# A change to a kernel

A Trainium2 kernel in Tile. Each change is traced through the code before it is run; then its result is given, and at the end why.

## The inputs

From the reference program:

~~~python
D_MODEL = 1024
BATCH = 1
SEQ = 1024
DEPTH = 1
CHUNK = 64
MIX_WIDTH = D_MODEL
ATTN_WIDTH = MIX_WIDTH // 2
N_HEADS = 8
HEAD_DIM = ATTN_WIDTH // N_HEADS
POOL_WIDTH = MIX_WIDTH - ATTN_WIDTH
POOL_WINDOWS = (2, 4, 8, 16)
N_POOL_GROUPS = len(POOL_WINDOWS)
POOL_GROUP = POOL_WIDTH // N_POOL_GROUPS
IN_WIDTH = 3 * ATTN_WIDTH + N_HEADS + POOL_WIDTH
D_FF = -(-(8 * D_MODEL) // (3 * 256)) * 256
Q_BLOCK = 128
EPS = 1e-6
kernel_name = "fox_pool_hybrid_block"
_drawn_inputs = setup_inputs
def setup_inputs(seed: int = 0) -> dict:
    key = jax.random.key(seed)
    ks = jax.random.split(key, 13)
    f32 = jnp.float32
    nrm = lambda k, shape, scale: jax.random.normal(k, shape, f32) * scale
    return {
        "x": jax.random.normal(ks[0], (BATCH, SEQ, D_MODEL), f32),
        "norm1_g": 1.0 + nrm(ks[1], (DEPTH, D_MODEL), 0.05),
        "w_in": nrm(ks[2], (DEPTH, D_MODEL, IN_WIDTH), D_MODEL ** -0.5),
        "b_forget": 2.0 + nrm(ks[3], (DEPTH, N_HEADS), 0.5),
        "w_pool": nrm(ks[4], (DEPTH, N_POOL_GROUPS, POOL_GROUP, POOL_GROUP), POOL_GROUP ** -0.5),
        "pool_scale": 1.0 + nrm(ks[5], (DEPTH, POOL_WIDTH), 0.1),
        "w_out": nrm(ks[6], (DEPTH, MIX_WIDTH, D_MODEL), MIX_WIDTH ** -0.5),
        "norm2_g": 1.0 + nrm(ks[7], (DEPTH, D_MODEL), 0.05),
        "w_gate": nrm(ks[8], (DEPTH, D_MODEL, D_FF), D_MODEL ** -0.5),
        "w_up": nrm(ks[9], (DEPTH, D_MODEL, D_FF), D_MODEL ** -0.5),
        "w_down": nrm(ks[10], (DEPTH, D_FF, D_MODEL), D_FF ** -0.5),
        "final_g": 1.0 + nrm(ks[11], (D_MODEL,), 0.05),
    }
def setup_inputs(seed=0):
    import zlib
    import numpy as np
    out = dict(_drawn_inputs(seed))
    spreads = {}
    factors = {}
    for name, (base, spread) in spreads.items():
        noise = np.random.default_rng([zlib.crc32(name.encode()), seed]).standard_normal(out[name].shape)
        drawn = base * np.exp(spread * noise) if base else spread * noise
        out[name] = __import__('jax').numpy.asarray(drawn.astype(out[name].dtype))
    for name, factor in factors.items():
        out[name] = (out[name] * factor).astype(out[name].dtype)
    return out
~~~

## The kernel

This version passes the check below. Parts that the changes do not touch are left out, as marked.

~~~python
from contextlib import ExitStack, contextmanager
import concourse.bass as bass
import concourse.tile as tile
from concourse import mybir
from concourse.masks import make_identity
from concourse._compat import with_exitstack
F32 = mybir.dt.float32
R = mybir.dt.float32r
AF = mybir.ActivationFunctionType
ALU = mybir.AluOpType
PSUM = bass.MemoryType.PSUM
DRAM = bass.MemoryType.DRAM
P = 128
S = 1024
D = 1024
NT = S // P
ND = D // P
H = 8
HD = 64
# ... lines 20 to 27 left out
NG = NF // 2
EPS = 1e-6
BIG = 1e38
# ... lines 31 to 53 left out
):
    nc = tc.nc
    xf, of = x[0], out[0]
# ... lines 57 to 64 left out
    dram = ctx.enter_context(tc.tile_pool(name="dram", bufs=1, space=DRAM))
    wpool = ctx.enter_context(pool("wpool", "right"))
# ... lines 67 to 74 left out
    def bank(name, tag, bufs, n=1):
        shape = [P, 512] if n == 1 else [P, n, 512]
        return ps_pool[1].tile(shape, F32, tag=tag, bufs=bufs, name=name)
# ... lines 78 to 83 left out
    nc.gpsimd.affine_select(
# ... lines 85 to 88 left out
        fill=BIG,
# ... lines 90 to 100 left out
    def split(hi, lo, src, eng=nc.vector):
        mark["hi"] = nc.scalar.activation(out=hi, in_=src, func=AF.Copy)
        return eng.tensor_tensor(out=lo, in0=src, in1=f32(hi), op=ALU.subtract)
# ... lines 104 to 111 left out
    def rms_rows(pl, src, gb, dst, name, spare=False, junk=None):
# ... lines 113 to 134 left out
    def mm3(ps, lh, ll, rh, rl, start, stop, read_open=False):
        kw = dict(skip_group_check=read_open)
        nc.tensor.matmul(ps, lh, rh, start=start, stop=False, **kw)
        nc.tensor.matmul(ps, lh, rl, start=False, stop=False, **kw)
        mark["mm"] = nc.tensor.matmul(ps, ll, rh, start=False, stop=stop, **kw)
    def wsplit(pl, src, name, tags=("wh", "wl"), nb=2, eng=nc.vector):
        wr = wpool.tile([P, 1024], F32, tag="wr", bufs=2, name=f"r_{name}")
# ... lines 142 to 151 left out
    def page_tiles(to, name):
        pl, tags, nb = to[0], to[1] if len(to) > 1 else ("wh", "wl"), to[2] if len(to) > 2 else 2
        if len(tags) == 1:
            both = pl.tile([P, 2, 1024], R, tag=tags[0], bufs=nb, name=f"hl_{name}")
            return both[:, 0, :], both[:, 1, :]
        return tuple(pl.tile([P, 1024], R, tag=t, bufs=nb, name=f"{x}_{name}") for x, t in zip("hl", tags))
# ... lines 158 to 168 left out
    def vsplit(ps, tt, p0):
        for k in range(2):
            src = ps[:, k * P : (k + 1) * P].rearrange("p (h e) -> p h e", e=HD)
# ... lines 172 to 176 left out
    with pool("early", "right") as ep:
# ... lines 178 to 204 left out
        for tt in range(2, NT):
# ... lines 206 to 250 left out
        def spread_norm(tt, rstd):
            for hs, spread in zip(HALVES, spreads):
                ins = nc.vector.scalar_tensor_tensor(
# ... lines 254 to 257 left out
        def row_rms(tt, before=()):
# ... lines 259 to 262 left out
        def first_rows():
# ... lines 264 to 269 left out
            with behind(mark["gcol"]):
                square = nc.vector.tensor_tensor_reduce(
                    out=junk[:, h1], in0=x0[:, h1], in1=x0[:, h1], scale=1.0 / D, scalar=EPS,
                    op0=ALU.mult, op1=ALU.add, accum_out=sums[1],
                )
            rstd = ep.tile([P, 1], F32, tag="rstd", bufs=4, name="rstd_a0")
            with behind(square):
                nc.vector.tensor_tensor(out=sums[0], in0=sums[0], in1=sums[1], op=ALU.add)
# ... lines 278 to 302 left out
        for tt in range(NT):
            xn = xts[tt]
            if tt > 1:
# ... lines 306 to 313 left out
                if tt == SPREAD_ROWS - 1:
                    for hs, spread in zip(HALVES, spreads):
                        nc.scalar.activation(out=gb[:, hs], in_=spread, func=AF.Copy)
            copies.append(transpose_split(xn, hTh, hTl, tt, f"a{tt}", ("t", 4)) if tt else None)
            ts = slice(tt * P, (tt + 1) * P)
            ps = bank(f"v01_{tt}", "s", 4)
            terms = [(c, k) for c in range(ND) for k in ("hh", "hl", "lh")] if tt else FIRST_ROW
            for n, (c, k) in enumerate(terms):
                nc.tensor.matmul(
                    ps[:, :VF], (hTl if k == "lh" else hTh)[:, c, ts], (wvl if k == "hl" else wvh)[:, c, :],
# ... lines 324 to 326 left out
            nc.vector.tensor_tensor(out=fl[:, tt, :], in0=ps[:, VW:VF], in1=bfb, op=ALU.add)
        with tc.issue_after(mark["rstd"].ins):
            nc.gpsimd.dma_start(out=pscale, in_=pool_scale[0].rearrange("(g p) -> p g", p=P))
        def ft(name):
            return ep.tile([P, NT, H], F32, name=name)
        fa, fe, fz, fz2, fs, fm = (ft(n) for n in ("fa", "fe", "fz", "fz2", "fs", "fm"))
# ... lines 333 to 335 left out
        nc.vector.tensor_scalar(out=fz2, in0=fe, scalar1=2.0, scalar2=None, op0=ALU.add)
# ... lines 337 to 339 left out
        nc.vector.tensor_scalar(
            out=fs, in0=fz2, scalar1=1.0 / 17, scalar2=1.0 / 15, op0=ALU.mult, op1=ALU.add
        )
        for n in range(13, 0, -2):
            nc.vector.tensor_tensor(out=fs, in0=fs, in1=fz2, op=ALU.mult)
            nc.vector.tensor_scalar(out=fs, in0=fs, scalar1=1.0 / n, scalar2=None, op0=ALU.add)
        nc.vector.tensor_tensor(out=fs, in0=fs, in1=fz, op=ALU.mult)
        nc.vector.tensor_scalar(out=fm, in0=fl, scalar1=0.0, scalar2=None, op0=ALU.min)
        nc.vector.scalar_tensor_tensor(
            out=fs, in0=fs, scalar=-2.0, in1=fm, op0=ALU.mult, op1=ALU.add
        )
        def decay():
            lfT = []
            for a in range(2):
                lfT.append(bank(f"lf{a}", "t", 4))
                for tt in range(4):
                    nc.tensor.transpose(lfT[a][0:H, tt * P : (tt + 1) * P], fs[:, 4 * a + tt, :], ident)
            def row(name, dt=F32):
                return ep.tile([P, S], dt, tag="x", bufs=4, name=name)[0:H, :]
# ... lines 359 to 363 left out
            for a in range(2):
                nc.vector.tensor_tensor_scan(
                    cc[:, a * 512 : (a + 1) * 512], lfT[a][0:H, :], zero,
                    0.0 if a == 0 else cc[:, 511:512], ALU.add, ALU.add,
                )
            split(chl[0], chl[1], cc)
            for n in range(2):
                chl.append(row(("nhi", "nlo")[n], R))
                nc.scalar.activation(out=chl[2 + n], in_=f32(chl[n]), func=AF.Copy, scale=-1.0)
            rows = [one, one, f32(chl[2]), f32(chl[3]), f32(chl[0]), f32(chl[1]), one, one]
            for n, row in enumerate(rows):
                (nc.sync if row is one else nc.gpsimd).dma_start(out=augd[:, n, :], in_=row)
        def mix(g):
            (ph, pl), (wph, wpl) = phl[g], wps[g]
            for tb in range(2):
                ts = slice(tb * 512, (tb + 1) * 512)
                ps = bank(f"m{g}_{tb}", *(("s", 4) if g > 1 else rotate("tp", 2)))
                mm3(ps, wph, wpl, ph[:, ts], pl[:, ts], True, True)
                if g > 1:
                    mo = e2(f"mo{g}_{tb}")[:, 0:512]
                else:
                    mo = ap_.tile([P, 512], F32, tag="th", bufs=4, name=f"mo{g}_{tb}")
                nc.scalar.activation(out=mo, in_=ps, func=AF.Copy, scale=pscale[:, g : g + 1])
                nc.sync.dma_start(out=mixd[NPAIR + g, :, ts], in_=mo)
        us, pfs, phl, wps = {}, {}, {}, {}
        def group_project(g, mid=None):
            with tc.issue_after(copies[NT - 1 if g < 3 else NT - 3].ins):
                wh, wl = wsplit(wpool, w_in_r[:, :, U0 + g * P : U0 + (g + 1) * P], f"u{g}", eng=nc.gpsimd)
# ... lines 392 to 396 left out
            with tc.issue_after(copies[NT - 1].ins):
                split(*wps[g], wpr, nc.gpsimd)
            u = us[g] = e2(f"u{g}")
            nc.vector.memset(u[:, 0:HALO], 0.0)
            for tb in range(2):
                ts = slice(tb * 512, (tb + 1) * 512)
                ps = bank(f"u{g}_{tb}", "s", 4)
                for c in range(ND):
                    mm3(ps, wh[:, c, :], wl[:, c, :], hTh[:, c, ts], hTl[:, c, ts], c == 0, c == ND - 1)
                nc.scalar.activation(out=u[:, HALO + tb * 512 : HALO + (tb + 1) * 512], in_=ps, func=AF.Copy)
                if mid and tb == 0:
                    mid()
        def group_pool(g, eng):
            u, w = us[g], WINDOWS[g]
            prev, d = u, 1
            while d < w:
# ... lines 413 to 415 left out
                eng.tensor_tensor(
                    out=nxt[:, HALO:], in0=prev[:, HALO:], in1=prev[:, HALO - d : HALO + S - d], op=ALU.add
# ... lines 418 to 420 left out
            nc.vector.scalar_tensor_tensor(
                out=pf[:, HALO:S], in0=prev[:, 2 * HALO :], scalar=1.0 / w, in1=u[:, 2 * HALO :],
# ... lines 423 to 434 left out
        def group_split(g, tiles):
            phl[g] = [t[:, 0:S] for t in tiles]
            split(*phl[g], pfs[g][:, 0:S])
        def early_split(g):
            group_split(g, [e2(f"ph{g}", R), e2(f"pl{g}", R)])
        pf01 = vpool.tile([P, 2, S], F32, tag="vc", bufs=1, name="pf01")
# ... lines 441 to 446 left out
        group_project(0, lambda: mix(3))
        group_pool(1, nc.vector)
        early_split(2)
        mix(2)
# ... lines 451 to 456 left out
    late_g = pool("attn", "right")
    ap_ = late_g.__enter__()
    stacks = {}
    def stack(name, j):
        return ap_.tile([P, S], R, tag=f"st{j}", bufs=6, name=name)
    def project(p, between=None):
        wqk = {}
        for kind in range(2):
            c0 = kind * AW + PAIR[p] * P
            wqk[kind] = [chunk(t, P) for t in wsplit(wpool, w_in_r[:, :, c0 : c0 + P], f"qk{kind}_{p}")]
        for kind in range(2):
# ... lines 468 to 471 left out
            if staged:
                lows = wpool.tile([P, 2, 512], R, tag="wr", bufs=2, name=f"lo{kind}_{p}")
# ... lines 474 to 481 left out
            for tb in range(2):
                ts = slice(tb * 512, (tb + 1) * 512)
                ps = bank(f"qk{kind}_{p}_{tb}", "m", 2)
                for c in range(ND):
                    mm3(ps, wh[:, c, :], wl[:, c, :], hTh[:, c, ts], hTl[:, c, ts], c == 0, c == ND - 1)
                    if c < ND - 1:
                        yield
                hi = ap_.tile([P, 512], R, tag="hi", bufs=2, name=f"hi{kind}_{p}_{tb}")
                nc.scalar.activation(out=hi, in_=ps, func=AF.Copy, scale=sc)
                if staged:
                    nc.vector.scalar_tensor_tensor(
                        out=lows[:, tb, :], in0=ps, scalar=sc, in1=f32(hi), op0=ALU.mult, op1=ALU.subtract
                    )
                for j in range(2):
                    js = slice(j * HD, (j + 1) * HD)
                    upper, lower = one[j][HD : 2 * HD, ts], two[j][0:HD, ts]
                    nc.sync.dma_start(out=f32(one[j][0:HD, ts]), in_=f32(hi[js, :]))
                    nc.sync.dma_start(out=f32((lower, upper)[kind]), in_=f32(hi[js, :]))
# ... lines 500 to 502 left out
                    else:
                        nc.vector.scalar_tensor_tensor(
                            out=low, in0=ps[js, :], scalar=sc, in1=f32(hi[js, :]), op0=ALU.mult, op1=ALU.subtract
                        )
                yield
    def project_v23():
# ... lines 509 to 511 left out
        for a in range(2):
            hl = wsplit(
                wpool, w_in_r[:, a * 4 : (a + 1) * 4, V_THEN : V_THEN + VW], f"v23_{a}"
            )
            wv.append([chunk(t, VW) for t in hl])
        for tt in range(NT):
            ts = slice(tt * P, (tt + 1) * P)
            ps = bank(f"v23_{tt}", "m", 2)
            for c in range(ND):
                wh, wl = wv[c // 4]
                mm3(
                    ps[:, :VW], hTh[:, c, ts], hTl[:, c, ts], wh[:, c % 4, :], wl[:, c % 4, :],
# ... lines 524 to 530 left out
    def scores(h, i):
# ... lines 532 to 535 left out
        ts = slice(i * P, (i + 1) * P)
        pr = ap_.tile([P, n], F32, tag=f"pr{i}", bufs=1, name=f"p{h}_{i}")
        mn = 3e38
        pieces = -(-n // 512)
        for n0 in range(0, n, n // pieces):
            n1 = n0 + n // pieces
            z = bank(f"z{h}_{i}_{n0}", *rotate("z", 3))[:, : n1 - n0]
            nc.tensor.matmul(z, q1[:, ts], k1[:, n0:n1], start=True, stop=False)
            nc.tensor.matmul(z, q2[0 : HD + AUG, ts], k2[0 : HD + AUG, n0:n1], start=False, stop=True)
            now = ap_.tile([P, 1], F32, tag="mn", bufs=8, name=f"mn{h}_{i}_{n0}")
            nc.vector.tensor_tensor_reduce(
                out=pr[:, n0:n1], in0=z, in1=wmask[:, S - n + n0 : S - n + n1], scale=1.0, scalar=mn,
                op0=ALU.add, op1=ALU.min, accum_out=now,
            )
            mn = now
        rs = ap_.tile([P, 1], F32, tag="rs", bufs=4, name=f"rs{h}_{i}")
        nc.scalar.activation(out=pr[:, :n], in_=pr[:, :n], func=AF.Exp, scale=-1.0, bias=mn, accum_out=rs)
        rr = ap_.tile([P, 1], F32, tag="rr", bufs=4, name=f"rr{h}_{i}")
# ... lines 554 to 558 left out
    def turn(h, sb, pc):
        spare = (h, sb) == (H - 1, NSB - 1) and pc > 1
        tp = bank(f"tp{h}_{sb}_{pc}", *(rotate("z", 3) if spare else rotate("tp", 2)))
# ... lines 562 to 569 left out
        th = ap_.tile([P, 512], R, tag="th", bufs=4, name=f"th{h}_{sb}_{pc}")
        tl = ap_.tile([P, 512], R, tag="tl", bufs=4, name=f"tl{h}_{sb}_{pc}")
        nc.scalar.activation(out=th[:, :w], in_=tp[:, :w], func=AF.Copy)
        nc.vector.tensor_tensor(out=tl[:, :w], in0=tp[:, :w], in1=f32(th[:, :w]), op=ALU.subtract)
        return spans, th, tl
    def values(h, sb, po, piece):
        p, j = divmod(h, 2)
        spans, th, tl = piece
        for s, o, first in spans:
            wd = (2 - first) * P
            for part in (th, tl):
                mark["pv"] = nc.tensor.matmul(
                    po[:, first * P : 2 * P], vt[p][:, s, j, :], part[:, o : o + wd],
                    start=(s == 0 and part is th), stop=(s == 2 * sb + 1 and part is tl),
                )
    def combine(h, sb, po):
# ... lines 586 to 588 left out
        at = ap_.tile([P, 256], F32, tag="at", bufs=2, name=f"at{h}_{sb}")
        nc.scalar.activation(out=at[mine, :], in_=po[other, 0:256], func=AF.Copy)
        nc.vector.tensor_tensor(out=at[mine, :], in0=po[mine, 0:256], in1=at[mine, :], op=ALU.add)
        nc.sync.dma_start(out=mixd[p, mine, sb * 256 : (sb + 1) * 256], in_=at[mine, :])
    NSB = NT // 2
    jobs = [(h, sb) for h in range(H) for sb in range(NSB)]
    AHEAD = {0: [], 1: [], 2: [], 3: []}
    def job_steps(n):
# ... lines 597 to 603 left out
        po = bank(f"po{h}_{sb}", "po", 1)
        steps = []
        held = []
        def tr(pc):
            held.append(turn(h, sb, pc))
        def pv(pc):
            values(h, sb, po, held[pc])
# ... lines 611 to 617 left out
        while t_steps or z_steps:
            if t_steps:
                steps.append(t_steps.pop(0))
            k = -(-len(z_steps) // max(1, len(t_steps)))
            for _ in range(k if t_steps else len(z_steps)):
                steps.append(z_steps.pop(0))
# ... lines 624 to 626 left out
    def attend(p, fill, counts, drain=True, events={}):
        if p == 0:
            for t in [(0, 0), (0, 1)]:
                begun.add(t)
                scores(*t)
        done = 0
        total = sum(counts)
        for n in range(2 * NSB):
            for do in events.get(n, []):
                do()
            steps = job_steps(2 * NSB * p + n)
            quota = counts[n]
            given = 0
            for k, step in enumerate(steps):
                for f in step:
                    f()
                want = quota * (k + 1) // len(steps)
                while given < want and next(fill, StopIteration) is not StopIteration:
                    given += 1
        if drain:
            for _ in fill:
                pass
    for n, _ in enumerate(project(0)):
        if n in (1, 9):
            g = 1 if n == 1 else 0
            group_split(g, [stack(f"ph{g}", 0), stack(f"pl{g}", 1)])
        if n in (7, 15):
            mix(1 if n == 7 else 0)
    def both(*gens):
        for g in gens:
            yield from g
    def page_source(kind, c):
        row = (PAIR[c] if c < NPAIR else c) * P
        return mixd[c] if kind == "mix" else w_out[0, row : row + P, :]
    sumd = {(kind, i): dram.tile([P, 4, 512], F32, name=f"sumd_{kind}{i}") for kind in ("mix", "wo") for i in range(2)}
    rounds = [("wo", 0), ("wo", 1), ("mix", 0), ("mix", 1)]
    quarters = {}
    def quarter_load(r):
        kind, i = rounds[r]
        t = quarters[r] = vpool.tile([P, 4, 512], F32, tag="vc", bufs=1, name=f"quarters{r}")
        for k in range(2):
            dst = t[:, 2 * k : 2 * k + 2, :].rearrange("p a e -> p (a e)")
            nc.sync.dma_start(out=dst, in_=page_source(kind, NPAIR + 2 * k + i))
    def quarter_sums(r):
        q0, q1, q2, q3 = (quarters[r][:, n, :] for n in range(4))
        def go(out, in0, in1, op=ALU.subtract):
            nc.gpsimd.tensor_tensor(out=out, in0=in0, in1=in1, op=op)
        if rounds[r][0] == "mix":
            go(q3, q1, q3, ALU.add)
            go(q1, q0, q1)
            go(q0, q3, q0)
            go(q2, q2, q0)
        else:
            go(q0, q1, q0)
            go(q1, q3, q1)
            go(q3, q3, q0)
            go(q2, q2, q3)
    def quarter_store(r):
        nc.sync.dma_start(out=sumd[rounds[r]], in_=quarters[r])
    def side(job):
        r, k = divmod(job, 3)
        return [lambda: (quarter_load, quarter_sums, quarter_store)[k](r)]
    attend(0, project(1), [5, 4, 4, 3, 8, 6, 6, 0], events={n: side(n) for n in range(8)})
    attend(
        1, both(project(2), project_v23()), [10, 7, 6, 8, 10, 8, 12, 0], events={n: side(8 + n) for n in range(4)}
    )
    W, VB, VC = (wpool,), (vpool, ("vb",), 1), (vpool, ("vc",), 1)
    ST0, ST1 = (ap_, ("st0", "st0"), 6), (ap_, ("st1", "st1"), 6)
    raw_pages, operands = {}, {}
    QUARTER = dict(
        mix=dict(P1=(0, 0), P2=(1, 0), P4=(1, 1), P6=0, P7=1, P3=2, P5=3),
        wo=dict(P1=(0, 0), P2=(1, 0), P3=(1, 1), P5=0, P7=1, P4=2, P6=3),
    )
    def raw_page(kind, c):
        t = raw_pages[kind, c] = wpool.tile([P, 1024], F32, tag="wr", bufs=2, name=f"r_{kind}{c}")
        if not isinstance(c, str):
            nc.sync.dma_start(out=t, in_=page_source(kind, c))
            return
        at = QUARTER[kind][c]
        for i in range(2):
            if isinstance(at, int):
                src = sumd[kind, i][:, at, :]
            else:
                src = page_source(kind, NPAIR + 2 * at[0] + i)[:, at[1] * 512 : (at[1] + 1) * 512]
            nc.sync.dma_start(out=t[:, i * 512 : (i + 1) * 512], in_=src)
    def split_page(kind, c, to, eng):
        pages = operands[kind, c] = page_tiles(to, f"{kind}{c}")
# ... lines 714 to 722 stand in the diff
    xw = ctx.enter_context(pool("xw"))
    XW = (("r1", 2), ("r0", 2), ("s1", 1), ("s2", 1), ("s3", 1), ("s4", 1))
    def xw_tile(tag, name, shape=None):
        return xw.tile(list(shape or (P, dict(XW)[tag], 1024)), F32, tag=tag, bufs=1, name=name)
    def xw_rows(order, name):
        rows, left = {}, list(order)
        for tag, n in XW:
            t = xw_tile(tag, f"{name}_{tag}")
            for k in range(n):
                rows[left.pop(0)] = t[:, k, :]
        return rows
    x2 = xw_rows([tt for a in range(NT // 2) for tt in (a, a + NT // 2)], "x2")
    junk2 = xw.tile([P, D], mybir.dt.bfloat16, name="junk2")
    x2d = [dram.tile([P, D], F32, name=f"x2d{tt}") for tt in range(NT)]
    def x2_load(tt):
        nc.sync.dma_start(out=x2[tt], in_=xf[tt * P : (tt + 1) * P, :])
    op_g = pool("outp")
    op = op_g.__enter__()
    row_banks = [("m", 2)]
    row_count = [0]
    def rows2(lhs, rhs, tt, name):
        ts = slice(tt * P, (tt + 1) * P)
        for hf in range(2):
            hs = slice(hf * 512, (hf + 1) * 512)
            ps = bank(f"{name}_{tt}_{hf}", *row_banks[row_count[0] % len(row_banks)])
            row_count[0] += 1
            for n, ((lh, ll), (rh, rl)) in enumerate(zip(lhs, rhs)):
                mm3(ps, lh[:, ts], ll[:, ts], rh[:, hs], rl[:, hs], n == 0, n == len(lhs) - 1)
# ... lines 751 to 844 stand in the diff
    def mix_halves(c):
        raw = vpool.tile([P, 2, 1024], F32, tag="va", bufs=1, name=f"r_mix{c}")[:, 0, :]
        hi, lo = page(("wr", "wr"), f"mix{c}")
        halves = [slice(a * 512, (a + 1) * 512) for a in range(2)]
        for hs in halves:
            nc.sync.dma_start(out=raw[:, hs], in_=mixd[c][:, hs])
        for hs in halves:
            split(hi[:, hs], lo[:, hs], raw[:, hs])
        return hi, lo
    last["lhs"].append(mix_halves(3))
    gb2 = wmask
    nc.sync.dma_start(out=gb2, in_=norm2_g[0].partition_broadcast(P))
    def last_row(tt):
        for hf, _ in enumerate(rows2(last["lhs"], last["rhs"], tt, "o2")):
            hs = slice(hf * 512, (hf + 1) * 512)
            mark["store", tt, hf] = nc.sync.dma_start(out=x2d[tt][:, hs], in_=x2[tt][:, hs])
    normed = {}
    def norm2(tt):
        return rms_rows(stat, x2[tt], gb2, x2[tt], f"b{tt}", junk=junk2)
    def norm2_aside(tt):
        ss = stat.tile([P, 1], F32, tag="ss", bufs=4, name=f"ss_b{tt}")
        nc.scalar.activation(out=junk2, in_=x2[tt], func=AF.Square, accum_out=ss)
        rstd = inv_rms(stat, ss, f"b{tt}")
        normed[tt] = [wk_tile("h", 10, f"nx{tt}_{a}") for a in range(2)]
        for a, t in enumerate(normed[tt]):
            hs = slice(a * 512, (a + 1) * 512)
            ins = nc.vector.scalar_tensor_tensor(
                out=t, in0=x2[tt][:, hs], scalar=rstd, in1=gb2[:, hs], op0=ALU.mult, op1=ALU.mult
            )
        return ins
    next(fill)
# ... lines 876 to 881 stand in the diff
    blk_g = pool("blk", "right")
    blk = blk_g.__enter__()
    KEYS = ("b11", "b21", "t2", "t3", "t1", "b22", "t4")
    IN_V = dict(b22h="va", t4h="vb", t4l="vc")
    def blk_tile(key, shape, dt, name):
        pl, tag = (vpool, IN_V[key]) if key in IN_V else (blk, key)
        return pl.tile(shape, dt, tag=tag, bufs=1, name=name)
    wgu = [w[0].rearrange("(c p) f -> p c f", p=P) for w in (w_gate, w_up)]
    BANKS = dict(zip([(c, n) for c in ("c1", "c2", "c3") for n in range(2)], ("z0", "z1", "z2", "tp0", "tp1", "po")))
    tbank = {}
    TURNS = dict(zip(ORDER, ("c3", "c2", "c1", "c3", "c1", "c2", "c3")))
    def turn2(tt):
        for a in range(2):
            at = (BANKS[TURNS[tt], a], 1) if tt != ORDER[-1] else ("m", 2)
            z = tbank[tt, a] = bank(f"tr{a}_b{tt}", *at)
            row = normed[tt][a] if tt in normed else x2[tt][:, a * 512 : (a + 1) * 512]
            for c in range(4):
                cs = slice(c * P, (c + 1) * P)
                mark["turn", tt] = nc.tensor.transpose(z[:, cs], row[:, cs], ident)
    def place(key, a, src, eng):
        ts = slice(a * P, (a + 1) * P)
        hi, lo = (t[:, :, ts] for t in blocks[key])
        return split(hi, lo, src.rearrange("p (c t) -> p c t", t=P), eng)
    def upper_blocks(a):
        place("b11", a, tbank[a, 0], nc.vector)
        place("b21", a, tbank[a, 1], nc.vector)
        for n in range(2):
            nc.scalar.activation(out=x2[a][:, n * 512 : (n + 1) * 512], in_=tbank[a, n], func=AF.Copy)
    def lower_steps(b):
        a = b - NT // 2
        b12, b22 = tbank[b, 0], tbank[b, 1]
        t1, t4 = x2[a][:, 0:512], x2[a][:, 512:D]
        t2, t3 = x2[b][:, 0:512], x2[b][:, 512:D]
        eng = nc.vector if b in ORDER[-2:] else nc.gpsimd
        def sub(out, in0, in1):
            return lambda: nc.vector.tensor_tensor(out=out, in0=in0, in1=in1, op=ALU.subtract)
        def copied():
            nc.scalar.activation(out=t3, in_=b12, func=AF.Copy)
            return sub(t3, b22, t3)()
        def block(key, src, eng):
            return lambda: place(key, a, src, eng)
        return dict(
            t1=sub(t1, b12, t1), t2=sub(t2, b22, t1), t3=copied, t4=sub(t4, t4, t2),
            T1=block("t1", t1, eng), T2=block("t2", t2, eng), T3=block("t3", t3, eng), T4=block("t4", t4, eng),
            B=block("b22", b22, nc.vector),
# ... lines 927 to 931 left out
    def turned_blocks(tt):
        (upper_blocks if tt < NT // 2 else lower_blocks)(tt)
    FIRST = ("P1", "P2", "P6", "P5", "P7", "P3", "P4")
    PRODUCTS = ("P1", "P2", "P6", "P7", "P5", "P3", "P4")
    BLOCK = dict(P1="b11", P2="b21", P6="t2", P7="t3", P5="t1", P3="b22", P4="t4")
    BANK = dict(P1="c1", P6="c1", P5="c1", P3="c1", P2="c2", P7="c3", P4="c3")
    FRESH = ("P1", "P2", "P7")
    CLOSING = ("P2", "P3", "P4")
    pages = {}
    count = [0]
    banks = {}
    def gu_page(name, src, raw=None):
        n = count[0]
        count[0] += 1
        hi, lo = page((("wh", "wl"), ("wh", "wl"), ("wr", "wr"))[n % 3], name)
        h2, l2 = (t.rearrange("p (g e) -> p g e", g=2) for t in (hi, lo))
        if raw:
            r = vpool.tile([P, 2, 1024], F32, tag=raw, bufs=1, name=f"r_{name}")[:, :, 0:512]
            for g in range(2):
                nc.sync.dma_start(out=r[:, g, :].rearrange("p (c e) -> p c e", e=P), in_=src[g])
            src = r
        if isinstance(src, list):
            for g in range(2):
                mark["page"] = split(h2[:, g, :], l2[:, g, :], src[g])
        else:
            mark["page"] = split(h2, l2, src, nc.gpsimd if raw else nc.vector)
        return hi, lo
    def product(j, k, n, cs=range(ND // 2)):
        if k in FRESH and 0 in cs:
            banks[BANK[k], n] = bank(f"gu{j}_{k}{n}", BANKS[BANK[k], n], 1)
        ps = banks[BANK[k], n]
        bh, bl = blocks[BLOCK[k]]
        wh, wl = pages[j, k]
        for c in cs:
            ws = slice(n * 512 + c * P, n * 512 + (c + 1) * P)
            mm3(
                ps, wh[:, ws], wl[:, ws], bh[:, c, :], bl[:, c, :],
                k in FRESH and c == 0, k in CLOSING and c == ND // 2 - 1, True,
            )
    src = [w[:, 0:4, 0:P] for w in wgu]
    pages[0, "P1"] = gu_page("gu0_P1", src, raw="vc")
    blocks = {k: [blk_tile(k + x, [P, ND // 2, 512], R, f"{k}{x}") for x in "hl"] for k in KEYS}
    raws = {}
    def gu_raw(j, f, halves=(0, 1)):
        if 0 in halves:
            raws[j, f] = xw_tile(f"r{f if j else 1 - f}", f"r{f}_{j}")
        f0 = (2 * j + f) * P
        cs = slice(halves[0] * 4, halves[-1] * 4 + 4)
        for n in range(2):
            dst = raws[j, f][:, n, :].rearrange("p (c e) -> p c e", e=P)
            nc.sync.dma_start(out=dst[:, cs, :], in_=wgu[n][:, cs, f0 : f0 + P])
    for n, tt in enumerate(ORDER):
        if n:
            last_row(tt)
            if n < NT - 1:
# ... lines 987 to 994 left out
    with tc.issue_after(mark["mm"].ins):
        product(0, "P1", 0)
    turn2(ORDER[-2])
    with tc.issue_after(mark["turn", ORDER[-2]].ins):
        product(0, "P1", 1)
# ... lines 1000 to 1004 left out
    def gu_parts(j):
        r0, r1 = raws[j, 0], raws[j, 1]
        return r0[:, :, 0:512], r0[:, :, 512:1024], r1[:, :, 0:512], r1[:, :, 512:1024]
    def gu_sums(j):
# ... lines 1009 to 1011 left out
        g(out=s1, in0=a21, in1=a22, op=ALU.add)
# ... lines 1013 to 1015 left out
        return dict(P1=a11, P2=a12, P6=s2, P7=s3, P5=s1, P3=s4, P4=a22)
    a11, a12, a21, a22 = gu_parts(0)
    s1, s2 = ([wk_tile("h", 10, f"s{i}_0{n}") for n in range(2)] for i in (1, 2))
    operands = {0: dict(P1=a11, P2=a12, P6=s2, P5=s1, P4=a22)}
    def first_page(k):
        pages[0, k] = gu_page(f"gu0_{k}", operands[0][k])
        return mark["page"]
    def sum1(n):
        return nc.vector.tensor_tensor(out=s1[n], in0=a21[:, n, :], in1=a22[:, n, :], op=ALU.add)
    def sum2(n):
        return nc.vector.tensor_tensor(out=s2[n], in0=s1[n], in1=a11[:, n, :], op=ALU.subtract)
    def sum3():
        s3 = operands[0]["P7"] = [wk_tile("h", 10, f"s3_0{n}") for n in range(2)]
        for n in range(2):
            ins = nc.vector.tensor_tensor(out=s3[n], in0=a11[:, n, :], in1=a21[:, n, :], op=ALU.subtract)
        return ins
    def sum4(n):
        s4 = operands[0].setdefault("P3", [])
# ... lines 1034 to 1037 left out
    def behind(do):
        def run():
            with tc.issue_after(mark["hi"].ins):
                return do()
        return run
    b6, b7 = ORDER[-2:]
    order = [
        lambda: first_page("P2"), step(b6, "t1"), step(b6, "t2"), lambda: norm2_aside(b7),
        lambda: sum1(0), lambda: sum1(1), step(b6, "T2"), lambda: sum2(0), lambda: sum2(1),
        lambda: turn2(b7), step(b7, "t1"), step(b7, "t2"), lambda: first_page("P6"), step(b7, "T2"),
        lambda: first_page("P5"), behind(step(b6, "T1")), behind(step(b7, "T1")),
        step(b6, "t3"), step(b6, "B"), step(b6, "T3"), step(b7, "t3"), step(b7, "B"), step(b7, "T3"),
        sum3, lambda: first_page("P7"), step(b6, "t4"), step(b7, "t4"), lambda: sum4(0), lambda: sum4(1),
        lambda: first_page("P3"), step(b6, "T4"), step(b7, "T4"),
        lambda: first_page("P4"),
    ]
    at = None
    for do in order:
        with tc.issue_after(at.ins) if at else ExitStack():
            ins = do()
        if ins is not None and ins.ins.engine == mybir.EngineType.DVE:
            at = ins
    snaps = {}
    def snap(j, key, n):
        tag = ("h", 10) if (j, key) == (0, "sU4") else ("su" if key == "sU2" else "sp", 2)
        t = snaps[j, key, n] = wk_tile(*tag, f"sn{j}_{key}{n}")
        nc.scalar.activation(out=t, in_=banks["c1", n], func=AF.Copy)
# ... lines 1065 to 1071 left out
    def corner(j, name, key, src, to):
        h = feature(j, name, to)
        q = wk_tile("q", 2, f"q{name}_{j}")
        if key is None:
            nc.scalar.activation(out=q, in_=banks[src, 0], func=AF.Silu)
            nc.vector.tensor_tensor(out=h, in0=banks[src, 1], in1=q, op=ALU.mult)
        else:
            nc.vector.tensor_tensor(out=q, in0=banks[src, 0], in1=snaps.pop((j, key, 0)), op=ALU.add)
            nc.scalar.activation(out=q, in_=q, func=AF.Silu)
            nc.vector.tensor_tensor(out=h, in0=banks[src, 1], in1=snaps.pop((j, key, 1)), op=ALU.add)
            nc.gpsimd.tensor_tensor(out=h, in0=h, in1=q, op=ALU.mult)
    def feature_sum(j, name, key, a, b, op):
        t = feature(j, name, key)
        eng = nc.gpsimd if j + 1 < NG else nc.vector
        eng.tensor_tensor(out=t, in0=feats[a], in1=feats[b], op=op)
    def spill(q=nc.scalar):
        while spills:
            d, h = spills.pop(0)
            q.dma_start(out=d, in_=h)
    def h22_from(j):
        return "P5" if j else "P7"
    def after(j, k):
        if k in ("P1", "P6", "P5"):
            for n in range(2):
                snap(j, dict(P1="sP1", P6="sU2", P5="sU4")[k], n)
        if k == ("P2" if j else "P5"):
            with tc.issue_after(at.ins) if j == 0 else ExitStack():
                corner(j, "h11", "sP1", "c2", "P1")
        if k == h22_from(j):
            corner(j, "h22", "sU4", "c3", "P4")
        if k == "P3":
            corner(j, "h12", None, "c1", None)
            feature_sum(j, "f1", "P5", "h12", "h22", ALU.add)
            feature_sum(j, "f2", "P6", "f1", "h11", ALU.subtract)
            feature_sum(j, "f3", "P7", "h11", "h12", ALU.subtract)
        if k == "P4":
            corner(j, "h21", "sU2", "c3", "P2")
            feature_sum(j, "f4", "P3", "h21", "f2", ALU.subtract)
    todo = [(j, k) for j in range(NG) for k in (PRODUCTS if j else FIRST)]
    for i, (j, k) in enumerate(todo):
        if i + 2 < len(todo):
            j2, k2 = todo[i + 2]
            if (j2, k2) not in pages:
                pages[j2, k2] = gu_page(f"gu{j2}_{k2}", operands[j2][k2])
            if k2 == "P3" and j2 + 1 < NG:
                gu_raw(j2 + 1, 0)
            if k2 == "P4" and j2 + 1 < NG:
                gu_raw(j2 + 1, 1)
                operands[j2 + 1] = gu_sums(j2 + 1)
# ... lines 1121 to 1130 left out
        after(j, k)
        pages.pop((j, k))
    gfb = wmask
    nc.sync.dma_start(out=gfb, in_=final_g.partition_broadcast(P))
    GROUPS = ((0, 1), (2, 3, 4), (5, 6, 7), (8, 9, 10))
    ORDER2 = ("P1", "P2", "P6", "P7", "P5", "P4", "P3")
# ... lines 1137 to 1139 left out
    SUMS = dict(P5="b21h", P6="b21l", P7="t2h", P4="t2l")
# ... lines 1141 to 1143 left out
    def down_raw(b, par):
# ... lines 1145 to 1149 left out
        for i, j in enumerate(g):
            f = 2 * j + par
            nc.sync.dma_start(out=t[:, i, :], in_=w_down[0, f * P : (f + 1) * P, :])
        moving[b, ("P1", "P2")[par]] = t[:, :, 0:512]
        moving[b, ("b12", "P3")[par]] = t[:, :, 512:D]
    def down_sum(b, k):
        a0, a1 = dict(P5=("b12", "P1"), P6=("P3", "P5"), P7=("P3", "b12"), P4=("P2", "P6"))[k]
        t = blk_tile(SUMS[k], [P, len(GROUPS[b]), 512], F32, f"sum{k}_{b}")
        eng = nc.gpsimd if b == 0 or (b, k) == (1, "P5") else nc.vector
        eng.tensor_tensor(out=t, in0=moving[b, a0], in1=moving[b, a1], op=ALU.subtract)
        moving[b, k] = t
    def down_load(i):
        b, k = steps2[i]
        n = len(GROUPS[b])
        if b == 0:
            r = wpool.tile([P, n, 512], F32, tag="wr", bufs=2, name=f"r_f{i}")
        else:
            r = blk_tile(("b11l", "b11h")[i % 2], [P, n, 512], F32, f"r_f{i}")
        for m, j in enumerate(GROUPS[b]):
            nc.sync.dma_start(out=r[:, m, :], in_=hsd[k, j])
        raw2[i] = r
    def down_page(i):
        b, k = steps2[i]
        n = len(GROUPS[b])
        fh, fl, wh, wl = (blk_tile(t, [P, n, 512], R, f"d{i}_{m}") for m, t in enumerate(PAGES[i % 2]))
        split(wh, wl, moving[b, k])
        split(fh, fl, raw2.pop(i))
# ... lines 1177 to 1182 left out
    for k in ("P5", "P6", "P7", "P4"):
        down_sum(0, k)
    x2 = xw_rows(range(NT), "x2f")
    for tt in range(NT):
# ... lines 1187 to 1194 left out
    def sides(tt):
        return halves if tt < NT // 2 else halves[::-1]
    LAST_ROW = NT // 2 - 1
    def final_early(tt):
        e = sides(tt)[0]
        part = early[tt] = late["p"].tile([P, 16], F32, name=f"sse{tt}")[:, 0:1]
        nc.scalar.activation(out=junk2[:, e], in_=x2[tt][:, e], func=AF.Square, accum_out=part)
        if tt == LAST_ROW:
            nc.gpsimd.tensor_scalar(out=part, in0=part, scalar1=1.0 / D, scalar2=EPS, op0=ALU.mult, op1=ALU.add)
        else:
            nc.gpsimd.tensor_scalar(out=part, in0=part, scalar1=D * EPS, scalar2=None, op0=ALU.add)
        nc.gpsimd.tensor_tensor(out=x2[tt][:, e], in0=x2[tt][:, e], in1=gfb[:, e], op=ALU.mult)
    def final_rms(tt):
# ... lines 1208 to 1211 left out
        nc.gpsimd.tensor_scalar(
            out=ms, in0=ss, scalar1=early[tt], scalar2=1.0 / D, op0=ALU.add, op1=ALU.mult
# ... lines 1214 to 1216 left out
    def final(tt):
# ... lines 1218 to 1224 left out
        with tc.issue_after(mark["sq"].ins):
            nc.scalar.activation(out=row[:, e], in_=row[:, e], func=AF.Copy, scale=rstd)
        (nc.scalar if tt == NT // 2 - 1 else nc.sync).dma_start(out=rows[:, e], in_=row[:, e])
    def last_block(ps, g, ts, operands):
        fh, fl, wh, wl = operands
        tt = LAST_ROW
# ... lines 1231 to 1233 left out
        total = early[tt]
        nc.vector.tensor_tensor(out=row[:, mids[1]], in0=ps[:, 256:512], in1=row[:, mids[1]], op=ALU.add)
        banks2 = [ps[:, 0:256], bank("dlast", *BANK3[-1])[:, 0:256]]
        for a in range(2):
            cs = slice(a * 256, (a + 1) * 256)
            for m in range(len(g)):
                mm3(
                    banks2[a], fh[:, m, ts], fl[:, m, ts], wh[:, m, cs], wl[:, m, cs],
                    a == 1 and m == 0, m == len(g) - 1, True,
                )
            at = nc.vector.tensor_tensor(out=row[:, mids[a]], in0=banks2[a], in1=row[:, mids[a]], op=ALU.add)
# ... lines 1245 to 1247 left out
            if a == 0:
                nc.gpsimd.tensor_tensor(out=total, in0=total, in1=sums[0], op=ALU.add)
        return at, sums[1], total
    ADDS = dict(P1=(0, 0), P2=(0, 0), P6=(1, 0), P7=(1, 1), P5=(1, 1), P4=(1, 0), P3=(0, 1))
    finished = []
    held = {}
    for i, (b, k) in enumerate(steps2):
        g = GROUPS[b]
        last_group = b == len(GROUPS) - 1
        more = b + 1 < len(GROUPS)
        if b and k in ("P1", "P2", "P6"):
            with tc.issue_after(added.ins):
                down_sum(b, dict(P1="P6", P2="P7", P6="P4")[k])
# ... lines 1261 to 1264 left out
        if k == "P6" and more:
            down_raw(b + 1, 0)
        if k == "P4" and more:
            down_sum(b + 1, "P5")
            down_raw(b + 1, 1)
        fh, fl, wh, wl = stationary.pop(i)
        for c in range(NT // 2):
            ts = slice(c * P, (c + 1) * P)
            kind = 1 if k in ("P1", "P6", "P5", "P3") else 3
            if k in ("P1", "P2", "P7"):
                held[kind, c] = bank(f"d{i}_{c}", *((BANK1[c], 1) if kind == 1 else BANK3[c]))
            ps = held[kind, c]
            if last_group and k == "P3" and c == LAST_ROW:
                added, ss, total = last_block(ps, g, ts, (fh, fl, wh, wl))
                final(finished[-1])
                with tc.issue_after(added.ins):
                    nc.vector.tensor_tensor(out=ss, in0=ss, in1=total, op=ALU.add)
# ... lines 1282 to 1285 left out
            for m in range(len(g)):
                mm3(
                    ps, fh[:, m, ts], fl[:, m, ts], wh[:, m, :], wl[:, m, :],
                    k in ("P1", "P2", "P7") and m == 0, k in ("P2", "P4", "P3") and m == len(g) - 1, True,
                )
            down, right = ADDS[k]
            row = x2[c + down * NT // 2][:, halves[right]]
            added = nc.vector.tensor_tensor(out=row, in0=ps, in1=row, op=ALU.add)
            if last_group and k in ("P6", "P5"):
                final_early(c + right * NT // 2)
            if last_group and k in ("P4", "P3"):
                tt = c + down * NT // 2
# ... lines 1298 to 1311 left out
def kernel(**inputs):
# ... lines 1313 to 1318 left out
    arrays, args = {}, []
    for name in _INS:
        a = _np.ascontiguousarray(inputs[name])
        arrays[f"in_{name}_dram"] = a
        args.append(
            nc.dram_tensor(f"in_{name}_dram", a.shape, _mybir.dt.from_np(a.dtype), kind="ExternalInput").ap()
        )
    for i, (shape, dtype) in enumerate(_OUTS):
        dt = _mybir.dt.from_np(_np.dtype(dtype))
        args.append(nc.dram_tensor(f"out_{i}_dram", shape, dt, kind="ExternalOutput").ap())
# ... lines 1329 to 1332 left out
~~~

## The check

Each version is built for the chip and then run in the instruction-level simulator with its race detector on. The run must end, and the outputs must be finite and agree with the reference within bounds. A version can fail by a data race, a semaphore race, a deadlock, NaN or inf, wrong values, a read of memory that it has not written, or a refusal by the build. The simulator fills memory that was never written with NaN and refuses most reads of bytes that still belong to an earlier tile. Tile gives a tile its slot at its first write; tiles of one tag take their slots in the order in which the code first writes them, while other ready work may be reordered; a deadlock over slots is found when the kernel is built.

## Change 1, to the kernel above

~~~diff
--- before.py
+++ after.py
@@ -714,9 +714,9 @@
         split(*pages, raw_pages.pop((kind, c)), eng)
     def first_chunk():
         for kind, to in (("mix", VB), ("wo", W)):
-            raw_page(kind, "P6")
-            split_page(kind, "P6", to, nc.gpsimd)
-        raw_page("mix", "P7")
+            raw_page(kind, 0)
+            split_page(kind, 0, to, nc.gpsimd)
+        raw_page("mix", "P2")
     attend(2, project(3, first_chunk), [5, 2, 1, 6, 14, 7, 7, 1])
     hpool_g.__exit__(None, None, None)
     ORDER = (0, 4, 1, 5, 2, 3, 6, 7)
@@ -751,94 +751,84 @@
             nc.vector.tensor_tensor(out=x2[tt][:, hs], in0=ps, in1=x2[tt][:, hs], op=ALU.add)
             yield
     M, O = (op, ("mh", "ml")), (op, ("oh", "ol"))
-    total = [ap_.tile([P, S], F32, tag="st0", bufs=6, name=f"total{n}") for n in range(2)]
-    def total_of(c):
-        return total[c // 2][:, c % 2 * 512 : (c % 2 + 1) * 512]
     def x2_half(tt, hf):
         return x2[tt][:, hf * 512 : (hf + 1) * 512]
-    def add_to(out, ps):
+    def half_load(tt, hf):
+        nc.sync.dma_start(out=x2_half(tt, hf), in_=xf[tt * P : (tt + 1) * P, hf * 512 : (hf + 1) * 512])
+    def add_to(tt, hf, ps):
+        out = x2_half(tt, hf)
         nc.vector.tensor_tensor(out=out, in0=ps, in1=out, op=ALU.add)
-    def add_total(c, *places):
-        for tt, hf in places:
-            out = x2_half(tt, hf)
-            nc.gpsimd.tensor_tensor(out=out, in0=out, in1=total_of(c), op=ALU.add)
     def part(ps, k, c, start, stop):
         (ah, al), (bh, bl) = operands["mix", k], operands["wo", k]
         for i in range(2):
             ts, hs = slice(i * 512 + c * P, i * 512 + (c + 1) * P), slice(i * 512, (i + 1) * 512)
             mm3(ps, ah[:, ts], al[:, ts], bh[:, hs], bl[:, hs], start and i == 0, stop and i == 1, True)
-    def whole(ps, tt, hf, start):
+    def whole(ps, tt, hf, start, stop):
         (ah, al), (bh, bl) = operands["mix", 0], operands["wo", 0]
         ts, hs = slice(tt * P, (tt + 1) * P), slice(hf * 512, (hf + 1) * 512)
-        mm3(ps, ah[:, ts], al[:, ts], bh[:, hs], bl[:, hs], start, True, True)
+        mm3(ps, ah[:, ts], al[:, ts], bh[:, hs], bl[:, hs], start, stop, True)
     NH = NT // 2
+    V, G = nc.vector, nc.gpsimd
     SPLITS = [
-        ("mix", "P7", M, nc.vector, -1), ("wo", "P7", O, nc.vector, 0),
-        ("mix", "P4", M, nc.vector, 2), ("wo", "P4", O, nc.vector, 3),
-        ("mix", "P1", VB, nc.gpsimd, 4), ("wo", "P1", W, nc.gpsimd, 5), ("wo", "P2", W, nc.gpsimd, 6),
-        ("mix", 0, VC, nc.gpsimd, 7), ("wo", 0, ST1, nc.vector, 8), ("mix", "P2", O, nc.vector, 11),
-        ("mix", "P5", M, nc.gpsimd, 12), ("wo", "P5", O, nc.gpsimd, 13), ("wo", 1, M, nc.gpsimd, 14),
-        ("mix", "P3", VB, nc.vector, 19), ("wo", "P3", W, nc.vector, 20), ("wo", 3, W, nc.gpsimd, 21),
-        ("mix", 1, O, nc.gpsimd, 22), ("mix", 2, M, nc.gpsimd, 25), ("wo", 2, O, nc.gpsimd, 26),
+        ("mix", "P2", M, G, -1), ("wo", "P2", O, V, 0), ("mix", "P7", M, G, 2), ("wo", "P7", O, V, 3),
+        ("mix", "P4", ST1, G, 5), ("wo", "P4", VC, V, 6), ("mix", "P1", M, G, 8), ("wo", "P1", O, V, 9),
+        ("mix", "P6", M, G, 12), ("wo", "P6", O, G, 13), ("mix", "P5", ST0, G, 14), ("wo", "P5", W, V, 15),
+        ("mix", "P3", ST1, G, 16), ("wo", "P3", VC, G, 18), ("wo", 1, O, V, 24), ("mix", 1, M, G, 24),
+        ("wo", 2, O, V, 26), ("mix", 2, M, G, 27), ("wo", 3, W, V, 30),
     ]
+    HALF_LOADS = {
+        0: [(0, 0), (1, 0)], 1: [(2, 0), (3, 0)], 5: [(4, 0), (5, 0)], 7: [(6, 0), (7, 0)],
+        12: [(0, 1), (1, 1)], 16: [(2, 1), (3, 1)],
+    }
     def ahead_of(s):
         for n, (kind, c, to, eng, at) in enumerate(SPLITS):
             if at == s:
                 split_page(kind, c, to, eng)
                 if n + 2 < len(SPLITS):
                     raw_page(*SPLITS[n + 2][:2])
+        for tt, hf in HALF_LOADS.get(s, []):
+            half_load(tt, hf)
     def output_steps():
         held = {}
         def fresh(k, c):
             held[c] = bank(f"{k}_{c}", "m", 2)
             return held[c]
-        def p6(c):
-            ps = fresh("o6", c)
-            part(ps, "P6", c, True, True)
-            nc.scalar.activation(out=total_of(c), in_=ps, func=AF.Copy)
-        def p7(c):
-            part(fresh("o7", c), "P7", c, True, False)
-            add_to(x2_half(NH + c, 1), held[c])
-        def p4(c):
-            part(held[c], "P4", c, False, True)
-            add_to(x2_half(NH + c, 0), held[c])
-        def p1(c):
-            part(fresh("o1", c), "P1", c, True, False)
-            add_to(total_of(c), held[c])
-            add_total(c, (NH + c, 0))
-        def p2(c):
-            part(held[c], "P2", c, False, False)
-            whole(held[c], c, 0, False)
-            add_to(x2_half(c, 0), held[c])
-        def p5(c):
-            part(fresh("o5", c), "P5", c, True, True)
-            add_to(total_of(c), held[c])
-            add_total(c, (c, 1), (NH + c, 1))
-        def p3(c):
-            part(fresh("o3", c), "P3", c, True, False)
-            whole(held[c], c, 1, False)
-            add_to(x2_half(c, 1), held[c])
-        def rest(c):
-            for hf in range(2):
-                ps = bank(f"o0_{c}_{hf}", "m", 2)
-                whole(ps, NH + c, hf, True)
-                add_to(x2_half(NH + c, hf), ps)
-        def pairs(*fs):
-            return [(f, 2 * n + c) for n in range(2) for f in fs for c in range(2)]
-        order = [(p6, c) for c in range(NH)] + pairs(p7, p4) + pairs(p1, p2)
-        order += [(f, c) for f in (p5, p3, rest) for c in range(NH)]
+        def alone(c):
+            for tt in (NH + 2 * c, NH + 2 * c + 1):
+                ps = fresh("o0", tt)
+                whole(ps, tt, 1, True, True)
+                add_to(tt, 1, ps)
+        def link(k, down, right, start, stop, more=False):
+            def do(c):
+                ps = fresh(f"o{k}", c) if start else held[c]
+                part(ps, k, c, start, stop and not more)
+                tt = c + down * NH
+                if more:
+                    whole(ps, tt, right, False, stop)
+                add_to(tt, right, ps)
+            return do
+        def chain(*links):
+            return [(link(*args), 2 * n + c) for n in range(2) for args in links for c in range(2)]
+        order = [(alone, 0), (alone, 1)]
+        order += chain(("P2", 0, 0, True, True, True))
+        order += chain(("P7", 1, 1, True, False), ("P4", 1, 0, False, True, True))
+        order += chain(
+            ("P1", 0, 0, True, False), ("P6", 1, 0, False, False), ("P5", 1, 1, False, False),
+            ("P3", 0, 1, False, True, True),
+        )
         for s, (f, c) in enumerate(order):
             ahead_of(s)
             f(c)
             yield
+        ahead_of(len(order))
     raw_page(*SPLITS[1][:2])
+    for tt in range(NH, NT):
+        half_load(tt, 1)
     ahead_of(-1)
-    for tt in (*range(NH, NT), *range(NH)):
-        x2_load(tt)
     fill = output_steps()
-    attend(3, fill, [3, 3, 4, 4, 4, 4, 3, 2], drain=False)
+    attend(3, fill, [2, 3, 4, 3, 4, 4, 3, 2], drain=False)
     last = {
-        k: [operands[kind, c] for c in (1, 2, 3) if (kind, c) in operands] for k, kind in (("lhs", "mix"), ("rhs", "wo"))
+        k: [operands[kind, c] for c in (1, 2) if (kind, c) in operands] for k, kind in (("lhs", "mix"), ("rhs", "wo"))
     }
     def page(tag, name):
         return [wpool.tile([P, 1024], R, tag=t, bufs=2, name=f"{name}_{x}") for t, x in zip(tag, "hl")]
@@ -876,6 +866,7 @@
     with tc.issue_after(mark["pv"].ins):
         for _ in fill:
             pass
+    last["rhs"].insert(2, operands["wo", 3])
     last_row(ORDER[0])
     norm2(ORDER[0])
     late_g.__exit__(None, None, None)
~~~

### Trace

1. The diff, hunk by hunk.
- `first_chunk`: splits mix page 0 (tag `vb`) and wo page 0 (`wh`/`wl`), then loads raw `"mix","P2"` into `wr`.
- Output block: `total` (two `st0` tiles) is removed. `half_load` replaces `x2_load`. The entries of `SPLITS` are new, over tags `mh/ml`, `oh/ol`, `vc`, `st0`, `st1`, `wh/wl`, `wr`; `HALF_LOADS` is new and loads halves of `x2`. The chains sit in PSUM tag `m` (2 bufs).
- After the loop: `ahead_of(len(order))`; the attend counts change; `last` is built from c in (1, 2).
- Last hunk: `last["rhs"].insert(2, operands["wo", 3])` after the fill is drained.

2. Do the products still sum to the right blocks? From `quarter_sums`, mix gives P6=A21+A22-A11, P7=A11-A21, P5=A21+A22, P3=A12-P6's page. For wo, P5=B12-B11, P7=B22-B12, P6=B22-B12+B11, and P4=B21 minus P6's page. The new links give:
- (0,0): P2 + whole, then P1.
- (1,1): whole from `alone`, then P7, then P1+P6+P5.
- (1,0): P7+P4+whole, then P1+P6.
- (0,1): P1+P6+P5+P3+whole.
These are the four Winograd blocks, each with page 0 added once. The algebra is sound.

3. PSUM. Each chain handles c = 2n and 2n+1, so two `m` banks are live, matching 2 bufs. Only the first matmul of a chain has start: `start and i == 0`, and `whole(..., False, stop)`. The partial sum is read while the group is open. The Trainium skill's PSUM page allows a synchronised read in the middle of a group, and Tile orders bank accesses. `add_to` has one PSUM input and one SBUF input on the Vector engine, which is legal.

4. Step numbers. `alone` takes 0–1, the P2 chain 2–5, P7/P4 6–13, and the last chain 14–29, so `len(order)` is 30. Operand readiness:
- P2 is split at -1 and 0, used at 2.
- P7 is split at 2 and 3, used at 6.
- P4 is split at 5 and 6, used at 8.
- P1 is split at 8 and 9, used at 14.
- P6 is split at 12 and 13, used at 16.
- P5 is split at 14 and 15, used at 18.
- P3 is split at 16 and 18, used at 20.
All come before their readers.

5. Slots of the page tags. `mh/ml`: P2, P7, P1 at 8 (P2 done at 5), P6 at 12 (P7 done at 11), mix 1 at 24 (P1 done at 23), mix 2 at 27 (P6 done at 25). `oh/ol` follows the same pattern. `vc`: P4 is last used at 13, P3 is written at 18. `st1`: P4's pair is free after 13, before P3 at 16. The stack lines are partly left out, so occupancy by pair 3 is not confirmed from print. None of these shows a cycle.

6. x2 halves. (4..7, 1) are loaded ahead of attend. (0..3, 0) are loaded at steps 0 and 1, first added at 2. (4..5, 0) at 5 and (6..7, 0) at 7, first added at 8 and 12. (0..1, 1) at 12 and (2..3, 1) at 16, first added at 20 and 28. All 16 halves are loaded before use.

7. How many steps does attend(3) actually run? `want = quota * (k + 1) // len(steps)` reaches `quota` at the last k, so the total is the sum of the counts: 2+3+4+3+4+4+3+2 = 25. With `drain=False`, steps 0 to 24 have run. The former counts sum to 27, and the former last split stood at step 26, so every split had run by then. Now the splits at 26 (`wo 2`), 27 (`mix 2`) and 30 (`wo 3`) have not run.

8. What does `last` contain? The comprehension filters on `if (kind, c) in operands`. At this point only `mix 1` and `wo 1` are present, both split at 24. So lhs=[mix1] and rhs=[wo1]. `last["lhs"].append(mix_halves(3))` gives [mix1, mix3], and the late `insert(2, ...)` on a one-element list gives [wo1, wo3]. `zip` in `rows2` then pairs mix1·wo1 and mix3·wo3. The product of page 2 never enters x2, which on its own would give wrong values.

9. What of the `wr` slots across the same boundary? At step 24 two splits fire. n=14 loads raw `SPLITS[16]` (wo 2), and n=15 loads raw `SPLITS[17]` (mix 2). Both `wr` slots (bufs=2) now hold raws whose splits are at 26 and 27.

10. Next in code order is `mix_halves(3)`, whose `page(("wr", "wr"), ...)` creates two `wr` tiles, hi and lo, written by `split`. Only later come `next(fill)` (step 25) and the drain, in which step 26 calls `raw_page` for `SPLITS[18]`, raw wo 3, also tag `wr`. The first-write order in the tag is therefore: raw wo 2, raw mix 2, mix3 hi, mix3 lo, raw wo 3.

11. Can mix3 hi and lo get slots? Raw wo 2 and raw mix 2 are freed by splits that need only pages whose earlier holders end by step 25. Those splits can be reordered ahead, so hi and lo can obtain both slots.

12. Can raw wo 3 then get a slot? It needs mix3 hi or lo released. Both are read by every `last_row`, through the last entry of `ORDER`, since `last["lhs"]` holds them. Each `last_row` also reads `operands["wo", 3]`, written at step 30 by `split(*pages, raw_pages.pop(...))`, which reads raw wo 3. The cycle is: raw wo 3 load, waits for mix3's release, waits for `last_row` matmuls, wait for the wo 3 pages, wait for raw wo 3.

13. Could another order dissolve it? Tiles of one tag are first written in code order, so raw wo 3 cannot overtake mix3 hi and lo. With two slots and both held by mix3, no third exists. If the load had been coded before `mix_halves`, as it would be with steps 26 and 27 inside attend, the cycle would not arise. Here 25 steps put it after.

14. Other places. The `wh/wl` tiles wo 0, wo P5 (last used at 27) and wo 3 at 30 fit in 2 bufs. The inserted rhs entry is made before `last_row(ORDER[0])`, so no missing name raises an error in Python.

15. Weighing. Two faults follow from the count of 25: a dropped page-2 product (wrong values, only if the program ran) and a closed wait cycle over the two `wr` slots. The second holds on every schedule and would be met while the kernel is built, before any value is computed. The forecast is a deadlock over slots.

Verdict before the run: it deadlocks (chance of passing: 3 in 100).

### Result

The version deadlocked.

~~~text
DeadlockException: Deadlock detected!
Tile r1_0_4782 (needed by I-4783, InstDMACopy from kernel.py::973) is waiting for a slot of tag 'r0' of pool 'xw' (bufs=1); all of that tag's slots are held by x2_r0_3529.
Tile r_wo3_4401 (needed by I-4402, InstDMACopy from kernel.py::703) is waiting for a slot of tag 'wr' of pool 'wpool' (bufs=2); all of that tag's slots are held by mix3_h_4381, mix3_l_4382.
Tile o2_4_0_4495 (needed by I-4496, InstMatmult from kernel.py::137) is waiting for a slot of tag 'm' of pool 'ps_attn' (bufs=2); all of that tag's slots are held by o2_0_0_4445, o2_0_1_4454.
If the tiles on a line above must be live at the same time, raise bufs= for their tag or give some of them another tag.
  line 1320, in kernel: with _tile.TileContext(nc, schedule_with_timeline_sim=True) as tc:
~~~

## Trying a fix

Steps 7 to 12 found this fault. On the message's `wr` line, `r_wo3_4401` waits while `mix3_h_4381` and `mix3_l_4382` hold both slots. The counts in `attend(3, ...)` must sum to 28, so that splits 26 and 27 precede `last` and `mix_halves(3)`, which also cures step 8's missing page.

~~~diff
--- before.py
+++ after.py
@@ -827,5 +827,5 @@
     ahead_of(-1)
     fill = output_steps()
-    attend(3, fill, [2, 3, 4, 3, 4, 4, 3, 2], drain=False)
+    attend(3, fill, [3, 3, 4, 4, 4, 4, 3, 3], drain=False)
     last = {
         k: [operands[kind, c] for c in (1, 2) if (kind, c) in operands] for k, kind in (("lhs", "mix"), ("rhs", "wo"))
~~~

Steps 0 to 27 now run first: raw wo 3 precedes both mix3 tiles, and `last` holds pages 1 and 2, so the insert at 2 lands beside mix3. One mix3 tile waits for the wo 3 split at step 30. That split needs only the pages of wo P5, last used at 27, so no cycle closes. The risk is a fault in lines left out or one that the deadlock hid; it weighs little. Chance of passing: 84 in 100.

The patched version passed the check.

The run confirms that the counts' sum was the fault and that page 2 now enters `last`; it was not run on a chip. The patch cures both faults for the check. It gives up three steps of the later drain and the change's counts. "must sum to 28" is too strong: 29 also runs splits 26 and 27 early and leaves `next(fill)` a step. "needs only the pages of wo P5" omits its own raw tile.

## Why change 1 failed

The rule that decides the case is the check's slot statement: tiles of one tag are first written in code order. Tiles made early and read late must therefore not hold all of a tag's slots ahead of a tile that their own readers need; here mix3 hi and lo held both. Before the change the counts summed to 27 and the last split stood at step 26, so every raw load preceded `mix_halves(3)`.

A second rule concerns values: the filter `if (kind, c) in operands` silently drops a page that is not yet split, so each page must be split before `last` is built, or be added to it later, as wo 3 is.

On a chip. The build stops while the instructions are being ordered, so no program exists and nothing reaches a chip.

The trace in hindsight. Steps 7, 9, 10 and 12 decided it: 25 steps run inside `attend`, two raws are outstanding, mix3 comes next in code order, and raw wo 3 comes behind it. The result settles that the cycle of step 12 is real and is met in the build.

Step 8's second fault, the missing page-2 product, was hidden by the deadlock, so no run showed it alone. Step 5's open point, the occupancy of the stack tags, rested on left-out lines, and the patched version built and passed with those tags as the change set them.

To carry over. When a change alters how many generator steps run before a later block of code, recount which tile creations and which dictionary entries now fall after that block. Then check every shared tag for long-lived tiles created ahead of one that their own readers need, and count whether they can hold all of its slots.
